# A change to a kernel

A Trainium2 kernel in Tile for eight cores. Each change is traced through the code before it is run; then its result is given, and at the end why.

## The inputs

From the reference program:

~~~python
D_MODEL = 1024
BATCH = 1
SEQ = 1024
DEPTH = 1
GRID_W = 64
CTX_LEN = 256
N_MIXERS = 2
M_HEADS = 4
M_DV = D_MODEL // M_HEADS
M_DK = M_DV // 2
M_CHUNK = 128
M_PROJ = 2 * M_HEADS * M_DK + 2 * M_HEADS * M_DV + 4 * M_HEADS
F_GROUPS = 8
F_GROUP_DIM = D_MODEL // F_GROUPS
FFN_DIM = 2816
CONV_W = 3
EPS = 1e-6
kernel_name = "hybrid_mlstm_fourier_dit_block"
_drawn_inputs = setup_float32
def setup_float32(seed: int = 0) -> dict:
    key = jax.random.key(0)
    ks = jax.random.split(key, 24)
    D, F = D_MODEL, FFN_DIM
    NA = (DEPTH + N_MIXERS - 1) // N_MIXERS
    NB = DEPTH // N_MIXERS
    nrm = jax.random.normal
    x = nrm(ks[0], (BATCH, SEQ, D), jnp.float32)
    c = nrm(ks[1], (BATCH, D), jnp.float32)
    ctx = nrm(ks[2], (BATCH, CTX_LEN, D), jnp.float32)
    c_ctx = nrm(ks[3], (D,), jnp.float32)
    ada_w = nrm(ks[4], (DEPTH, D, 6 * D), jnp.float32) * D ** -0.5
    ada_b = 0.02 * nrm(ks[5], (DEPTH, 6 * D), jnp.float32)
    pre_mix_g = 1.0 + 0.05 * nrm(ks[6], (DEPTH, D), jnp.float32)
    post_mix_g = 1.0 + 0.05 * nrm(ks[7], (DEPTH, D), jnp.float32)
    pre_ffn_g = 1.0 + 0.05 * nrm(ks[8], (DEPTH, D), jnp.float32)
    post_ffn_g = 1.0 + 0.05 * nrm(ks[9], (DEPTH, D), jnp.float32)
    ffn_up_w = nrm(ks[10], (DEPTH, D, 2 * F), jnp.float32) * D ** -0.5
    ffn_conv_w = nrm(ks[11], (DEPTH, CONV_W, F), jnp.float32) * CONV_W ** -0.5
    ffn_conv_b = 0.02 * nrm(ks[12], (DEPTH, F), jnp.float32)
    ffn_down_w = nrm(ks[13], (DEPTH, F, D), jnp.float32) * F ** -0.5
    m_in_w = nrm(ks[14], (NA, D, M_PROJ), jnp.float32) * D ** -0.5
    lin_b = 0.02 * nrm(ks[15], (NA, M_PROJ - 4 * M_HEADS), jnp.float32)
    f_base = jnp.linspace(3.0, 6.0, M_HEADS, dtype=jnp.float32)
    gn = 0.1 * nrm(ks[16], (NA, 4, M_HEADS), jnp.float32)
    gate_b = gn + jnp.stack([jnp.zeros_like(f_base), f_base, jnp.zeros_like(f_base), f_base])[None]
    m_in_b = jnp.concatenate([lin_b, gate_b.reshape(NA, 4 * M_HEADS)], axis=-1)
    m_norm_g = 1.0 + 0.05 * nrm(ks[17], (NA, M_HEADS * M_DV), jnp.float32)
    m_out_w = nrm(ks[18], (NA, M_HEADS * M_DV, D), jnp.float32) * (M_HEADS * M_DV) ** -0.5
    f_out_w = nrm(ks[19], (NB, D, D), jnp.float32) * D ** -0.5
    f_out_b = 0.02 * nrm(ks[20], (NB, D), jnp.float32)
    return {"x": x, "c": c, "ctx": ctx, "c_ctx": c_ctx,
            "ada_w": ada_w, "ada_b": ada_b,
            "pre_mix_g": pre_mix_g, "post_mix_g": post_mix_g,
            "pre_ffn_g": pre_ffn_g, "post_ffn_g": post_ffn_g,
            "ffn_up_w": ffn_up_w, "ffn_conv_w": ffn_conv_w, "ffn_conv_b": ffn_conv_b,
            "ffn_down_w": ffn_down_w,
            "m_in_w": m_in_w, "m_in_b": m_in_b, "m_norm_g": m_norm_g, "m_out_w": m_out_w,
            "f_out_w": f_out_w, "f_out_b": f_out_b}
def setup_float32(seed=0):
    import zlib
    import numpy as np
    out = dict(_drawn_inputs(seed))
    spreads = {}
    factors = {'ffn_conv_b': 7.751}
    for name, (base, spread) in spreads.items():
        noise = np.random.default_rng([zlib.crc32(name.encode()), seed]).standard_normal(out[name].shape)
        drawn = base * np.exp(spread * noise) if base else spread * noise
        out[name] = __import__('jax').numpy.asarray(drawn.astype(out[name].dtype))
    for name, factor in factors.items():
        out[name] = (out[name] * factor).astype(out[name].dtype)
    return out
def setup_inputs():
    return {k: jnp.asarray(v).astype(jnp.bfloat16) for k, v in setup_float32(0).items()}
~~~

## The kernel

This version passes the check below.

~~~python
import concourse.bass as bass
from concourse import libnrt, mybir
AX = ("core_a", "core_b", "hbm")
BF = mybir.dt.bfloat16
F32 = mybir.dt.float32
ACT = mybir.ActivationFunctionType
ALU = mybir.AluOpType
AXX = mybir.AxisListType.X
EPS = 1e-6
NEG = -1e30
def input_shard_spec():
    return {
        "c": (None, AX),
        "c_ctx": (AX,),
        "ada_w": (None, AX, None),
    }
def kernel(tc, ins, outs):
    nc = tc.nc
    out = outs[0]
    class Ordered:
        def __init__(self, engine):
            self.engine = engine
        def __getattr__(self, name):
            call = getattr(self.engine, name)
            def run(*args, **kw):
                done = call(*args, **kw)
                if hasattr(done, "ins"):
                    tc.keep_in_program_order(done)
                return done
            return run
    V, S, G, T, Y = (Ordered(e) for e in (nc.vector, nc.scalar, nc.gpsimd, nc.tensor, nc.sync))
    ds = bass.ds
    x, ctx = ins["x"], ins["ctx"]
    w_in, b_in = ins["m_in_w"], ins["m_in_b"]
    with tc.sbuf_pool(name="sb", bufs=1) as sb, tc.sbuf_pool(name="wk", bufs=4) as wk, tc.psum_pool(
        name="ps", bufs=6
    ) as psp, tc.psum_pool(name="pacc", bufs=1) as pacc:
        def ps(shape, dtype=F32):
            return psp.tile(shape, dtype, name="ps", tag="ps")
        def st(shape, dtype, name, tag=None):
            return sb.tile(shape, dtype, name=name, tag=tag or name)
        sync_dep = mybir.DependencyInfo(mybir.DependencyClass.Sync, mybir.DependencyReason.DATA)
        def after(ins_, first):
            tc.add_manual_dep(ins_.ins, first.ins.name, sync_dep, reason="hold")
            return ins_
        c2 = st([128, 2], BF, "c2")
        S.dma_start(out=c2[:, 0:1], in_=ins["c"][0].unsqueeze(1))
        S.dma_start(out=c2[:, 1:2], in_=ins["c_ctx"][:].unsqueeze(1))
        adaw = st([128, 6144], BF, "adaw")
        Y.dma_start(out=adaw[:, 0:2048], in_=ins["ada_w"][0, :, 0:2048])
        def rows(ap):
            return ap.rearrange("(a b) -> a b", b=128)
        vr = st([56, 128], BF, "vr")
        S.dma_start(out=vr[0:48, :], in_=rows(ins["ada_b"][0]))
        S.dma_start(out=vr[48:56, :], in_=rows(ins["pre_mix_g"][0]))
        S.preload_act_table_set("natural_log_exp_and_others")
        idf = st([128, 128], F32, "idf")
        G.memset(idf[:], 1.0)
        G.affine_select(out=idf[:], in_=idf[:], compare_op=ALU.is_equal, fill=0.0, base=0, pattern=[[-1, 128]], channel_multiplier=1)
        idb = st([128, 128], BF, "idb")
        G.tensor_copy(idb[:], idf[:])
        nidb = st([128, 128], BF, "nidb")
        onesf = st([128, 128], F32, "onesf")
        V.memset(onesf[:], 1.0)
        onesb = st([1, 128], BF, "onesb")
        V.memset(onesb[:], 1.0)
        mhalf = st([128, 6], F32, "mhalf")
        G.memset(mhalf[:], -0.5)
        stk = st([128, 3, 128], F32, "stk")
        V.memset(stk[:], 1.0)
        for a in range(3):
            sgn = 1 if a != 1 else -1
            G.affine_select(out=stk[:, a, :], in_=stk[:, a, :], compare_op=ALU.is_ge, fill=0.0, base=0, pattern=[[sgn, 128]], channel_multiplier=-sgn)
        G.tensor_scalar_mul(nidb[:], idf[:], -1.0)
        pid = nc.partition_id()
        hd = pid // 2
        par = pid % 2
        partner = hd * 2 + par * (-1) + 1
        xx = [st([128, 2, 2, 1024], BF, f"xx{n}", tag=f"w{n}") for n in range(3)]
        xt = [xx[i // 2][:, 0, i % 2] for i in range(6)]
        xs = [xx[i // 2][:, 1, i % 2] for i in range(6)]
        for i in range(4):
            Y.dma_start(
                out=xt[2 + i], in_=x[0, ds(128 * i + par * (512 + 128 * (3 - 2 * i)), 128), :]
            )
        def ctx_load(i):
            return dict(out=xt[i], in_=ctx[0, ds(128 * i + par * (128 * (1 - 2 * i)), 128), :])
        Y.dma_start(**ctx_load(0))
        vr1 = st([30, 128], BF, "vr1")
        vr2 = st([88, 128], BF, "vr2")
        w3 = w_in[0].rearrange("(k p) n -> p k n", p=128)
        gw16 = st([128, 8, 16], BF, "gw16")
        wkk = st([128, 8, 128], BF, "wkk")
        wq = st([128, 8, 128], BF, "wq")
        wv = st([128, 8, 260], BF, "wv")
        wo = st([128, 8, 256], BF, "wo")
        brow = st([1, 260], BF, "brow")
        b16 = st([1, 16], BF, "b16")
        tri = st([128, 2, 128], F32, "tri")
        msk = st([128, 2, 128], BF, "msk")
        G.tensor_copy(tri[:], stk[:, ds(par, 2), :])
        G.tensor_scalar(out=msk[:], in0=tri[:], scalar1=-1.0, scalar2=-NEG, op0=ALU.add, op1=ALU.mult)
        vv = st([128, 6, 257], BF, "vv")
        V.memset(vv[:, :, 256:257], 1.0)
        ex = st([128, 12], F32, "ex")
        V.memset(ex[:], 0.0)
        rm = st([128, 12], F32, "rm")
        V.memset(rm[:, 0:1], 0.0)
        V.memset(rm[:, 7:8], NEG)
        sq = st([128, 4, 5], F32, "sq")
        V.memset(sq[:], 0.0)
        def rsq(o, i, scale):
            G.tensor_scalar(out=o, in0=i, scalar1=scale, scalar2=EPS, op0=ALU.mult, op1=ALU.add)
            G.tensor_tensor(o, o, mhalf[:, 0 : o.shape[1]], op=ALU.pow)
        epsc = st([128, 1], F32, "epsc")
        V.memset(epsc[:], EPS)
        def rsa(o, i, scale):
            S.activation(o, i, ACT.Ln, scale=scale, bias=epsc[:])
            return S.activation(o, o, ACT.Exp, scale=-0.5)
        wout = [st([128, 4, 1024], BF, f"wout{i}", tag=f"w{9 + i}") for i in range(2)]
        xr = st([128, 1024], BF, "xr")
        u3 = ins["ffn_up_w"][0].rearrange("(k p) n -> p k n", p=128)
        d3 = ins["ffn_down_w"][0].rearrange("(f p) n -> p f n", p=128)
        pieces = [("u", q) for q in range(6)] + [("d", 0)]
        for g in (3, 4):
            pieces += [("u", 2 * g), ("u", 2 * g + 1), ("d", g - 2)]
        pieces += [("u", 10), ("d", 3), ("d", 4), ("d", 5)]
        slots = [f"w{i}" for i in (0, 1, 2, 3, 4, 5, 6, 7, 8, 9, 10, 0, 1, 2, 3, 4, 5)]
        fw = {}
        def load(n, gate=None):
            kind, q = pieces[n]
            t = st([128, 4096], BF, f"fw{n}", tag=slots[n])
            if kind == "u":
                v = t[:].rearrange("p (a k n) -> p a k n", a=2, k=8)
                d = [Y.dma_start(out=v[:, a], in_=u3[:, :, a * 2816 + q * 256 : a * 2816 + q * 256 + 256]) for a in range(2)]
            else:
                v = t[:].rearrange("p (f n) -> p f n", n=1024)
                d = [
                    Y.dma_start(out=v[:, 2 * h : 2 * h + 2], in_=d3[:, 4 * q + 2 * h : 4 * q + 2 * h + 2, :])
                    for h in range(2 if q < 5 else 1)
                ]
            if gate is not None:
                for i in d:
                    after(i, gate)
            fw[(kind, q)] = v
        adas = st([128, 96], F32, "adas")
        adr1 = st([128, 8, 32], F32, "adr1")
        adr2 = st([128, 8, 64], F32, "adr2")
        mx = st([128, 2], F32, "mx")
        mall = st([128, 8, 2], F32, "mall")
        stx = st([128, 258], BF, "stx")
        stall = st([128, 8, 258], BF, "stall")
        yT = st([128, 2, 512], BF, "yT")
        yall = st([128, 2, 8, 64], BF, "yall")
        V.memset(stx[:, 257:258], 0.0)
        fin = [st([128, 256], BF, f"fin{q}") for q in range(4)]
        fa = [st([128, 8, 512], BF, f"fa{h}") for h in range(2)]
        fq = [fa[q // 2][:].rearrange("p a b -> p (a b)")[:, (q % 2) * 2048 : (q % 2) * 2048 + 2048].rearrange("p (r n) -> p r n", n=256) for q in range(4)]
        with tc.collective(
            replica_groups=[list(range(8))],
            shared_outs=[adr1[:], adr2[:], mall[:], stall[:], yall[:], fa[0][:], fa[1][:]],
            sems=9,
        ) as cc:
            sems = list(cc.sems)
            def bcast(o, i, **kw):
                s = sems.pop(0)
                inc = cc.remote_dma_broadcast_einops(o, i, remote_sem=s, **kw)
                tc.keep_in_program_order(cc.last_trigger)
                cc.wait_inc(s, inc, acquire=[o])
            ce = st([128, 2], F32, "ce")
            S.activation(ce[:], c2[:], ACT.Exp, scale=-1.0)
            V.tensor_scalar_add(ce[:], ce[:], 1.0)
            V.reciprocal(ce[:], ce[:])
            csil = st([128, 2], BF, "csil")
            V.tensor_tensor(csil[:], c2[:], ce[:], op=ALU.mult)
            pv = pacc.tile([128, 56], BF, name="pv", tag="acc0")
            T.transpose(pv[:], vr[:], idb[0:56, 0:56])
            vt = st([128, 86], F32, "vt")
            S.copy(vt[:, 0:56], pv[:])
            pa = ps([128, 32])
            for ct in range(16):
                T.matmul(pa[:, 2 * ct : 2 * ct + 2], lhsT=adaw[:, ct * 128 : (ct + 1) * 128], rhs=csil[:], start=True, stop=True)
            b16v = b16[:].rearrange("p (g h) -> p g h", h=4)
            ad1 = V.tensor_copy(adas[:, 0:32], pa[:, 0:32])
            bcast(adr1[:], adas[:, 0:32], repeat="R p f -> S p R f")
            def held(**kw):
                after(Y.dma_start(**kw), ad1)
            held(out=gw16[:], in_=w3[:, :, 3072:3088])
            held(out=b16[:], in_=b_in[0:1, 3072:3088])
            held(out=brow[:, 0:256], in_=b_in[0:1, ds(hd * 256 + 1024, 256)])
            for h in range(2):
                held(out=wv[:, 4 * h : 4 * h + 4, 0:256], in_=w3[:, 4 * h : 4 * h + 4, ds(hd * 256 + 1024, 256)])
                if h == 0:
                    held(**ctx_load(1))
            held(out=wq[:], in_=w3[:, :, ds(hd * 128, 128)])
            held(out=vr1[28:30, :], in_=rows(b_in[0, ds(hd * 256 + 2048, 256)]))
            held(out=vr1[26:27, :], in_=b_in[0:1, ds(hd * 128, 128)])
            held(out=vr1[27:28, :], in_=b_in[0:1, ds(hd * 128 + 512, 128)])
            for row, name in [(0, "pre_ffn_g"), (8, "post_mix_g"), (16, "post_ffn_g")]:
                held(out=vr1[row : row + 8, :], in_=rows(ins[name][0]))
            held(out=vr1[24:26, :], in_=rows(ins["m_norm_g"][0, ds(hd * 256, 256)]))
            held(out=wkk[:], in_=w3[:, :, ds(hd * 128 + 512, 128)])
            held(out=xr[0:64, :], in_=x[0, ds(pid * 64, 64), :])
            held(out=xr[64:128, :], in_=x[0, ds(hd * (-128) + par * 64 + 896, 64), :])
            held(out=wo[:], in_=w3[:, :, ds(hd * 256 + 2048, 256)])
            held(out=vr2[0:66, :], in_=ins["ffn_conv_w"][0].rearrange("j (a b) -> (j a) b", b=128))
            held(out=vr2[66:88, :], in_=rows(ins["ffn_conv_b"][0]))
            wo3 = ins["m_out_w"][0].rearrange("(k p) n -> p k n", p=128)
            held(out=adaw[:, 2048:6144], in_=ins["ada_w"][0, :, 2048:6144])
            for i in range(2):
                held(out=wout[i][:], in_=wo3[:, 4 * i : 4 * i + 4, :])
            bb = st([128, 260], F32, "bb")
            def warm(n, rhs):
                p = ps([128, 512])
                for _ in range(n):
                    T.matmul(p[:, 0 : rhs.shape[1]], lhsT=idb[:], rhs=rhs, start=True, stop=True)
            warm(24, nidb[:])
            ss = st([128, 6], F32, "ss")
            rs = st([128, 6], F32, "rs")
            junk = st([128, 1024], BF, "junk")
            junk2 = st([128, 1024], BF, "junk2")
            def square(i, act):
                if act:
                    S.activation(junk[:], xt[i], ACT.Square, accum_out=ss[:, i : i + 1])
                else:
                    V.scalar_tensor_tensor(junk2[:], in0=xt[i], scalar=1.0, in1=xt[i], op0=ALU.mult, op1=ALU.mult, accum_out=ss[:, i : i + 1])
            dg = st([128, 6, 128], BF, "dg")
            def diags(lo):
                for i in (lo, lo + 1):
                    V.tensor_scalar_mul(dg[:, i, :], idb[:], rs[:, i : i + 1])
            def turn(o, i, k):
                T.matmul(o, lhsT=xt[i][:, k * 128 : (k + 1) * 128], rhs=dg[:, i, :], start=True, stop=True)
            def affine(o, i, a, b, act):
                if act:
                    return S.activation(o, i, ACT.Identity, scale=a, bias=b)
                else:
                    return V.tensor_scalar(out=o, in0=i, scalar1=a, scalar2=b, op0=ALU.mult, op1=ALU.add)
            hxT = st([128, 8, 768], BF, "hxT")
            mod = st([128, 48, 2], F32, "mod")
            B1 = st([128, 8, 2], F32, "B1")
            ng = st([128, 2], F32, "ng")
            bo = st([128, 2], F32, "bo")
            A1 = st([128, 8, 2], F32, "A1")
            square(2, True)
            square(3, False)
            rsa(rs[:, 2:4], ss[:, 2:4], 1.0 / 1024)
            square(4, True)
            square(5, False)
            rsa(rs[:, 4:6], ss[:, 4:6], 1.0 / 1024)
            diags(2)
            kk = (0, 1, 2, 5, 3, 6, 4, 7)
            ptx = {k: ps([128, 512]) for k in kk[:6]}
            for k in kk[6:]:
                ptx[k] = pacc.tile([128, 512], F32, name="ptx", tag=f"acc{kk.index(k) % 2}")
            for i in range(2):
                for k in kk:
                    turn(ptx[k][:, i * 128 : (i + 1) * 128], 2 + i, k)
            V.tensor_reduce(out=mod[:, 0:16, :].rearrange("p a b -> p (a b)"), in_=adr1[:].rearrange("p r f -> p f r"), axis=AXX, op=ALU.add)
            diags(4)
            for k in kk:
                for i in range(2, 4):
                    turn(ptx[k][:, i * 128 : (i + 1) * 128], 2 + i, k)
            for j in range(2):
                V.tensor_tensor(A1[:, :, j], mod[:, 8:16, j], vt[:, 8:16], op=ALU.add)
                V.scalar_tensor_tensor(A1[:, :, j], in0=A1[:, :, j], scalar=1.0, in1=vt[:, 48:56], op0=ALU.add, op1=ALU.mult)
                V.tensor_tensor(B1[:, :, j], mod[:, 0:8, j], vt[:, 0:8], op=ALU.add)
            square(0, True)
            for n, k in enumerate(kk):
                affine(hxT[:, k, 256:768], ptx[k][:], A1[:, k, 0:1], B1[:, k, 0:1], k > 4)
                if n == 3:
                    square(1, True)
                    rsa(rs[:, 0:2], ss[:, 0:2], 1.0 / 1024)
                    diags(0)
            G.tensor_copy(brow[:, 256:258].unsqueeze(2), b16v[:, ds(par * 2, 2), ds(hd, 1)])
            G.tensor_copy(brow[:, 258:260].unsqueeze(2), b16v[:, ds(par * (-2) + 2, 2), ds(hd, 1)])
            gwv = gw16[:].rearrange("p k (g h) -> p k g h", h=4)
            G.tensor_copy(wv[:, :, 256:258].unsqueeze(3), gwv[:, :, ds(par * 2, 2), ds(hd, 1)])
            G.tensor_copy(wv[:, :, 258:260].unsqueeze(3), gwv[:, :, ds(par * (-2) + 2, 2), ds(hd, 1)])
            lz = st([128, 2, 11], F32, "lz")
            V.memset(lz[:, :, 6:7], 0.0)
            li, z = lz[:, 0], lz[:, 1]
            def vmm(p, i, k, n):
                T.matmul(p[:], lhsT=hxT[:, k, i * 128 : (i + 1) * 128], rhs=wv[:, k, :], start=(n == 0), stop=(n == 7))
            def vevac(p, i):
                V.tensor_tensor(lz[:, :, i], p[:, 256:258], bb[:, 256:258], op=ALU.add)
                if i >= 2:
                    V.tensor_tensor(lz[:, :, 12 - i], p[:, 258:260], bb[:, 258:260], op=ALU.add)
                V.tensor_tensor(vv[:, i, 0:256], p[:, 0:256], bb[:, 0:256], op=ALU.add)
            p0, p1 = ps([128, 260]), ps([128, 260])
            pb = ps([128, 260])
            T.matmul(pb[:], lhsT=onesb[:], rhs=brow[:, 0:260], start=True, stop=True)
            ptc = [ps([128, 2, 256]) for i in range(2)] + [pacc.tile([128, 2, 256], F32, name="ptc", tag=f"acc{i}") for i in range(2)]
            for n, k in enumerate(kk):
                if n == 6:
                    for kc in range(4):
                        for i in range(2):
                            turn(ptc[kc // 2][:, kc % 2, i * 128 : (i + 1) * 128], i, kc)
                vmm(p0, 2, k, n)
                vmm(p1, 3, k, n)
            for k in range(4, 8):
                for i in range(2):
                    turn(ptc[k // 2][:, k % 2, i * 128 : (i + 1) * 128], i, k)
            S.copy(bb[:], pb[:])
            for k in (0, 2, 1, 3, 4, 5, 6, 7):
                affine(hxT[:, k, 0:256], ptc[k // 2][:, k % 2, :], A1[:, k, 1:2], B1[:, k, 1:2], k > 1)
            vevac(p0, 2)
            vevac(p1, 3)
            for i in (4, 5, 0, 1):
                p0 = ps([128, 260])
                for k in range(8):
                    vmm(p0, i, k, k)
                vevac(p0, i)
                if i == 5:
                    pv1 = ps([128, 30], BF)
                    T.transpose(pv1[:], vr1[:], idb[0:30, 0:30])
                    S.copy(vt[:, 56:86], pv1[:])
                    V.tensor_scalar_mul(ng[:], vt[:, 80:82], 0.5)
                    V.tensor_scalar_mul(bo[:], vt[:, 84:86], 0.5)
            qT = st([128, 512], BF, "qT")
            kT = st([128, 768], BF, "kT")
            sg = st([128, 2, 512], F32, "sg")
            def oproj(ct, p, ks):
                for k in ks:
                    T.matmul(p[:], lhsT=wo[:, k, ct * 128 : ct * 128 + 128], rhs=hxT[:, k, 256:768], start=(k == 0), stop=(k == 7))
            def gate(ct, p):
                S.activation(sg[:, ct], p[:], ACT.Tanh, scale=0.5, bias=bo[:, ct : ct + 1])
                return V.tensor_scalar(out=sg[:, ct], in0=sg[:, ct], scalar1=1.0, scalar2=ng[:, ct : ct + 1], op0=ALU.add, op1=ALU.mult)
            vt2 = st([128, 88], F32, "vt2")
            lf = st([128, 11], F32, "lf")
            V.scalar_tensor_tensor(lf[:], in0=z, scalar=-1.0, in1=z, op0=ALU.mult, op1=ALU.max)
            S.activation(lf[:], lf[:], ACT.Exp, scale=-1.0)
            ln = S.activation(lf[:], lf[:], ACT.Ln, bias=1.0)
            S.preload_act_table_set("exp_and_others")
            S.activation(junk[:], xr[:], ACT.Square, scale=1.0 / 32, accum_out=sq[:, 3, 0:1])
            V.scalar_tensor_tensor(lf[:], in0=z, scalar=0.0, in1=lf[:], op0=ALU.min, op1=ALU.subtract)
            V.tensor_tensor_scan(ex[:, 1:7], onesf[:, 0:6], lf[:, 0:6], 0.0, ALU.mult, ALU.add)
            V.tensor_tensor_scan(ex[:, 8:12], onesf[:, 0:4], lf[:, 7:11], 0.0, ALU.mult, ALU.add)
            pq = ps([128, 512])
            for k in range(8):
                T.matmul(pq[:], lhsT=wq[:, k, :], rhs=hxT[:, k, 256:768], start=(k == 0), stop=(k == 7))
            V.tensor_scalar(out=qT[:], in0=pq[:], scalar1=vt[:, 82:83], scalar2=128.0 ** -0.5, op0=ALU.add, op1=ALU.mult)
            pvt = ps([128, 88], BF)
            T.transpose(pvt[:], vr2[:], idb[0:88, 0:88])
            S.copy(vt2[:], pvt[:])
            pg = ps([128, 11])
            T.matmul(pg[:], lhsT=onesf[:], rhs=ex[:, 0:11], start=True, stop=False)
            T.matmul(pg[:, 0:6], lhsT=tri[:, 0, :], rhs=lf[:, 0:6], start=False, stop=False)
            T.matmul(pg[:, 7:11], lhsT=tri[:, 1, :], rhs=lf[:, 7:11], start=False, stop=True)
            Gs = st([128, 11], F32, "Gs")
            V.tensor_copy(Gs[:], pg[:])
            a10 = st([128, 11], F32, "a10")
            V.tensor_tensor(a10[:], li, Gs[:], op=ALU.subtract)
            ab = st([128, 11], BF, "ab")
            V.tensor_copy(ab[:], a10[:])
            abf = st([128, 11], F32, "abf")
            V.tensor_copy(abf[:], ab[:])
            pkc = ps([128, 256])
            for k in range(8):
                T.matmul(pkc[:], lhsT=wkk[:, k, :], rhs=hxT[:, k, 0:256], start=(k == 0), stop=(k == 7))
            S.activation(kT[:, 0:256], pkc[:], ACT.Identity, bias=vt[:, 83:84])
            pt = ps([11, 128])
            T.transpose(pt[:], abf[:], idf[:])
            tm = st([11, 1], F32, "tm")
            V.tensor_reduce(out=tm[:], in_=pt[:], axis=AXX, op=ALU.max)
            dm = st([128, 8], F32, "dm")
            def diag(d):
                pd = ps([128, 4, 128])
                for j in range(4):
                    col = 2 + j if d == 0 else 7 + j
                    T.matmul(pd[:, j, :], lhsT=ab[:, col : col + 1].to_broadcast([128, 128]), rhs=idb[:], start=True, stop=False)
                    T.matmul(pd[:, j, :], lhsT=idb[:], rhs=msk[:, 1 - d, :], start=False, stop=True)
                V.tensor_reduce(out=dm[:, 4 * d : 4 * d + 4], in_=pd[:], axis=AXX, op=ALU.max)
            diag(0)
            pm = ps([128, 11])
            T.matmul(pm[:], lhsT=tm[:].to_broadcast([11, 128]), rhs=idf[0:11, 0:11], start=True, stop=True)
            tms = st([128, 11], F32, "tms")
            V.tensor_copy(tms[:], pm[:])
            V.tensor_tensor_scan(rm[:, 1:7], tms[:, 0:6], tms[:, 0:6], 0.0, ALU.max, ALU.max)
            V.tensor_tensor_scan(rm[:, 8:12], tms[:, 7:11], tms[:, 7:11], NEG, ALU.max, ALU.max)
            M = st([128, 8], F32, "M")
            Mb = st([128, 8], BF, "Mb")
            V.tensor_tensor(mx[:, 0:1], Gs[:, 6:7], rm[:, 6:7], op=ALU.add)
            V.tensor_tensor(M[:, 0:4], dm[:, 0:4], rm[:, 2:6], op=ALU.max)
            mxi = V.tensor_copy(mx[:, 1:2], mx[:, 0:1])
            V.tensor_copy(Mb[:, 0:4], M[:, 0:4])
            nMe = st([128, 1], F32, "nMe")
            V.tensor_scalar_mul(nMe[:], rm[:, 6:7], -1.0)
            bcast(mall[:], mx[:], repeat="R p f -> S p R f")
            diag(1)
            ws = st([128, 6], F32, "ws")
            S.activation(ws[:], a10[:, 0:6], ACT.Exp, bias=nMe[:])
            V.tensor_tensor(M[:, 4:8], dm[:, 4:8], rm[:, 7:11], op=ALU.max)
            min_ = st([128, 2], F32, "min_")
            G.tensor_copy(min_[:], mall[:, ds(partner, 1), :].squeeze(1))
            G.tensor_scalar(out=Mb[:, 4:8], in0=M[:, 4:8], scalar1=min_[:, 0:1], scalar2=None, op0=ALU.max)
            for n in range(2):
                load(n, mxi)
            mv = st([128, 32], F32, "mv")
            A2 = st([128, 8], F32, "A2")
            pgc = st([128, 2, 8], BF, "pgc")
            pgb = st([128, 2, 1024], BF, "pgb")
            def ada_cols():
                V.tensor_reduce(out=mod[:, 16:48, :].rearrange("p a b -> p (a b)"), in_=adr2[:].rearrange("p r f -> p f r"), axis=AXX, op=ALU.add)
                V.tensor_tensor(mv[:], mod[:, 16:48, 0], vt[:, 16:48], op=ALU.add)
                V.scalar_tensor_tensor(A2[:], in0=mv[:, 16:24], scalar=1.0, in1=vt[:, 56:64], op0=ALU.add, op1=ALU.mult)
                V.tensor_tensor(pgc[:, 0, :], mv[:, 0:8], vt[:, 64:72], op=ALU.mult)
                V.tensor_tensor(pgc[:, 1, :], mv[:, 24:32], vt[:, 72:80], op=ALU.mult)
            def ada_rows(a):
                for hf in range(2):
                    p = ps([128, 4, 128])
                    for k in range(4):
                        kx = hf * 4 + k
                        T.matmul(p[:, k, :], lhsT=pgc[:, a, kx : kx + 1].to_broadcast([128, 128]), rhs=idb[:], start=True, stop=True)
                    S.copy(pgb[:, a, hf * 512 : (hf + 1) * 512], p[:].rearrange("p a b -> p (a b)"))
            Pn = [fa[0][:, i, :] for i in range(6)]
            Pf = [fa[1][:, i, :] for i in range(4)]
            def brow_mm(p, j, col, d, masked):
                T.matmul(p[:, j * 128 : (j + 1) * 128], lhsT=Mb[:, col : col + 1].to_broadcast([128, 128]), rhs=nidb[:], start=True, stop=not masked)
                if masked:
                    T.matmul(p[:, j * 128 : (j + 1) * 128], lhsT=idb[:], rhs=msk[:, d, :], start=False, stop=True)
            def score(i):
                pS = ps([128, 512])
                T.matmul(pS[:], lhsT=kT[:, i * 128 : (i + 1) * 128], rhs=qT[:], start=True, stop=True)
                return pS
            def near(i, pS, p):
                lo = max(0, i - 2) * 128
                E = wk.tile([128, 512], F32, name="E", tag="E")
                S.activation(E[:, lo:], p[:, lo:], ACT.Exp, bias=a10[:, i : i + 1])
                V.tensor_tensor(Pn[i][:, lo:], pS[:, lo:], E[:, lo:], op=ALU.mult)
            pk = ps([128, 512])
            def kmm(ks):
                for k in ks:
                    T.matmul(pk[:], lhsT=wkk[:, k, :], rhs=hxT[:, k, 256:768], start=(k == 0), stop=(k == 7))
            kmm(range(4))
            pbc = ps([128, 512])
            for j in range(4):
                brow_mm(pbc, j, j, 0, False)
            near(0, score(0), pbc)
            near(1, score(1), pbc)
            kmm(range(4, 8))
            S.activation(kT[:, 256:768], pk[:], ACT.Identity, bias=vt[:, 83:84])
            kw = st([128, 6, 128], BF, "kw")
            pkk = pacc.tile([128, 6, 128], BF, name="pkk", tag="acc0")
            pa2 = ps([128, 64])
            for ct in range(32):
                T.matmul(pa2[:, 2 * ct : 2 * ct + 2], lhsT=adaw[:, (16 + ct) * 128 : (17 + ct) * 128], rhs=csil[:], start=True, stop=True)
            S.copy(adas[:, 32:96], pa2[:])
            bcast(adr2[:], adas[:, 32:96], repeat="R p f -> S p R f")
            def state():
                pc = pacc.tile([128, 257], F32, name="pc", tag="acc1")
                for i in range(6):
                    T.matmul(pc[:], lhsT=kw[:, i, :], rhs=vv[:, i, :], start=(i == 0), stop=(i == 5))
                sx = V.tensor_copy(stx[:, 0:257], pc[:])
                bcast(stall[:], stx[:], repeat="R p f -> S p R f")
                for n in range(2, 5):
                    load(n, sx)
            t1 = fa[1][:, 4:8, :].bitcast(F32)
            hs = st([128, 4, 256], F32, "hs", tag="wv")
            hj = st([128, 256], BF, "hj")
            hss = st([128, 4], F32, "hss")
            hr = st([128, 4], F32, "hr")
            rn = st([128, 8], F32, "rn")
            yb = st([128, 4, 256], BF, "yb")
            Cin = st([128, 258], BF, "Cin")
            pns = []
            def floor(c, p):
                V.tensor_scalar(out=rn[:, c : c + 1], in0=p[:, 256:257], scalar1=-1.0, scalar2=fl[:, c : c + 1], op0=ALU.mult, op1=ALU.max)
            def pv_near(j):
                p = pacc.tile([128, 257], F32, name="pn", tag=f"acc{j}") if j < 2 else ps([128, 257])
                for i in range(3 + j):
                    T.matmul(p[:], lhsT=Pn[i][:, j * 128 : (j + 1) * 128], rhs=vv[:, i, :], start=(i == 0), stop=(i == 2 + j))
                floor(j, p)
                V.tensor_tensor(rn[:, j : j + 1], rn[:, j : j + 1], p[:, 256:257], op=ALU.max)
                pns.append(p)
            mt = st([128, 8], F32, "mt")
            fl = st([128, 8], F32, "fl")
            for o in range(4):
                pS = score(2 + o)
                p = ps([128, 512])
                for j in range(o, 4):
                    brow_mm(p, j, j, 0, j == o)
                near(2 + o, pS, p)
                if o == 0:
                    for i in range(6):
                        T.transpose(pkk[:, i, :], kT[:, i * 128 : (i + 1) * 128], idb[:])
                p = ps([128, 512])
                for j in range(o + 1):
                    brow_mm(p, j, 7 - j, 1, j == o)
                hi = (o + 1) * 128
                E = wk.tile([128, 512], F32, name="E", tag="E")
                S.activation(E[:, :hi], p[:, :hi], ACT.Exp, bias=a10[:, 10 - o : 11 - o])
                V.tensor_tensor(Pf[o][:, :hi], pS[:, :hi], E[:, :hi], op=ALU.mult)
                if o == 0:
                    for i in range(6):
                        V.tensor_scalar_mul(kw[:, i, :], pkk[:, i, :], ws[:, i : i + 1])
                if o == 1:
                    state()
                if o == 1:
                    V.tensor_tensor(mt[:, 0:4], Gs[:, 2:6], Mb[:, 0:4], op=ALU.add)
                    V.tensor_tensor(mt[:, 4:8], Gs[:, 7:11], Mb[:, 4:8], op=ALU.add)
                    S.activation(fl[:], mt[:], ACT.Exp, scale=-1.0)
                if o in (1, 2):
                    pv_near(o - 1)
            p = ps([128, 512])
            for j in range(4):
                brow_mm(p, j, 7 - j, 1, False)
            E = wk.tile([128, 512], F32, name="E", tag="E")
            S.activation(E[:], p[:], ACT.Exp, bias=min_[:, 0:1])
            qb = st([128, 512], BF, "qb")
            V.tensor_tensor(qb[:], qT[:], E[:], op=ALU.mult)
            G.tensor_copy(Cin[:], stall[:, ds(partner, 1), :].squeeze(1))
            pv_near(2)
            pv_near(3)
            V.reciprocal(rn[:, 0:4], rn[:, 0:4])
            for j in range(4):
                S.activation(t1[:, j, :], pns[j][:, 0:256], ACT.Copy, scale=rn[:, j : j + 1])
            pfs = [ps([128, 257]) for _ in range(4)]
            js = (3, 2, 1, 0)
            for n, j in enumerate(js):
                p = pfs[n]
                for i in range(j, 4):
                    T.matmul(p[:], lhsT=Pf[i][:, j * 128 : (j + 1) * 128], rhs=vv[:, 2 + i, :], start=(i == j), stop=False)
            for n, j in enumerate(js):
                T.matmul(pfs[n][:], lhsT=qb[:, j * 128 : (j + 1) * 128], rhs=Cin[:, 0:257], start=False, stop=True)
            po = [pacc.tile([128, 512], F32, name="po", tag=f"acc{i}") for i in range(2)]
            for n in range(4):
                floor(4 + n, pfs[n])
            for n in range(4):
                V.tensor_tensor(rn[:, 4 + n : 5 + n], rn[:, 4 + n : 5 + n], pfs[n][:, 256:257], op=ALU.max)
            V.reciprocal(rn[:, 4:8], rn[:, 4:8])
            py = [ps([128, 512], BF) for _ in range(2)]
            def turn_y(b):
                for n in (2 * b, 2 * b + 1):
                    j = js[n]
                    V.tensor_scalar_mul(yb[:, j, :], hs[:, n, :], hr[:, n : n + 1])
                    for ct in range(2):
                        T.transpose(py[ct][:, j * 128 : (j + 1) * 128], yb[:, j, ct * 128 : (ct + 1) * 128], idb[:])
            for b in range(2):
                for n in (2 * b, 2 * b + 1):
                    j = js[n]
                    V.scalar_tensor_tensor(hs[:, n, :], in0=pfs[n][:, 0:256], scalar=rn[:, 4 + n : 5 + n], in1=t1[:, j, :], op0=ALU.mult, op1=ALU.add)
                    S.activation(hj[:], hs[:, n, :], ACT.Square, accum_out=hss[:, n : n + 1])
                rsq(hr[:, 2 * b : 2 * b + 2], hss[:, 2 * b : 2 * b + 2], 1.0 / 256)
                if b == 0:
                    oproj(0, po[0], range(8))
                    th = S.activation(sg[:, 0], po[0][:], ACT.Tanh, scale=0.5, bias=bo[:, 0:1])
            V.tensor_scalar(out=sg[:, 0], in0=sg[:, 0], scalar1=1.0, scalar2=ng[:, 0:1], op0=ALU.add, op1=ALU.mult)
            oproj(1, po[1], range(8))
            turn_y(0)
            ada_cols()
            turn_y(1)
            gate(1, po[1])
            yi = V.tensor_tensor(yT[:, 0, :], sg[:, 0], py[0][:], op=ALU.mult)
            V.tensor_tensor(yT[:, 1, :], sg[:, 1], py[1][:], op=ALU.mult)
            ada_rows(0)
            ada_rows(1)
            bcast(yall[:], yT[:], rearrange="R p c (S t) -> S p c R t")
            S.preload_act_table_set("natural_log_exp_and_others")
            for n in range(5, 9):
                load(n, yi)
            warm(3, yT[:, 0, :])
            u = st([128, 1024], F32, "u", tag="hxT")
            xg = st([128, 1024], F32, "xg", tag="wv")
            for h in range(2):
                sl = slice(h * 512, h * 512 + 512)
                V.scalar_tensor_tensor(xg[:, sl], in0=xr[:, sl], scalar=2.0 / 1024, in1=pgb[:, 0, sl], op0=ALU.mult, op1=ALU.mult)
            x1 = st([128, 1024], F32, "x1", tag="sg")
            cuts = [slice(0, 256), slice(256, 512), slice(512, 768), slice(768, 896), slice(896, 1024)]
            Y2 = 1.0 / 32
            for c, sl in enumerate(cuts):
                w = sl.stop - sl.start
                p = ps([128, w])
                n = 0
                for hh in range(4):
                    for ct in range(2):
                        T.matmul(p[:], lhsT=yall[:, ct, 2 * hh : 2 * hh + 2, :].rearrange("p r t -> p (r t)"), rhs=wout[hh // 2][:, (2 * hh + ct) % 4, sl], start=(n == 0), stop=(n == 7))
                        n += 1
                V.tensor_tensor(u[:, sl], p[:], pgb[:, 0, sl], op=ALU.mult)
                S.activation(junk[:, sl], p[:], ACT.Square, scale=Y2, accum_out=sq[:, 0, c : c + 1])
                V.scalar_tensor_tensor(junk2[:, sl], in0=p[:], scalar=1.0, in1=xg[:, sl], op0=ALU.mult, op1=ALU.mult, accum_out=sq[:, 2, c : c + 1])
                if c < 4:
                    S.activation(junk[:, sl], u[:, sl], ACT.Square, scale=Y2, accum_out=sq[:, 1, c : c + 1])
                else:
                    V.scalar_tensor_tensor(junk2[:, sl], in0=u[:, sl], scalar=Y2 * Y2, in1=u[:, sl], op0=ALU.mult, op1=ALU.mult, accum_out=sq[:, 1, c : c + 1])
            for n in range(9, 17):
                load(n)
            warm(14, yT[:, 1, :])
            sm = st([128, 4], F32, "sm")
            V.tensor_reduce(out=sm[:], in_=sq[:], axis=AXX, op=ALU.add)
            r1 = st([128, 1], F32, "r1")
            rsa(r1[:], sm[:, 0:1], 1.0)
            xe = st([128, 1], F32, "xe")
            V.tensor_scalar_add(xe[:], sm[:, 3:4], EPS)
            r2 = st([128, 1], F32, "r2")
            S.activation(r2[:], sm[:, 1:2], ACT.Identity, scale=r1[:], bias=sm[:, 2:3])
            S.activation(r2[:], r2[:], ACT.Ln, scale=r1[:], bias=xe[:])
            S.activation(r2[:], r2[:], ACT.Exp, scale=-0.5)
            dr = st([128, 128], BF, "dr")
            S.activation(dr[:], idb[:], ACT.Copy, scale=r2[:])
            xn = st([128, 1024], BF, "xn", tag="junk2")
            hx2T = st([128, 8, 128], BF, "hx2T")
            ph = [ps([128, 4, 128]) for _ in range(2)]
            for hf in range(2):
                sl = slice(hf * 512, (hf + 1) * 512)
                V.scalar_tensor_tensor(xn[:, sl], in0=u[:, sl], scalar=r1[:], in1=xr[:, sl], op0=ALU.mult, op1=ALU.add)
                for k in range(4):
                    T.matmul(ph[hf][:, k, :], lhsT=xn[:, (4 * hf + k) * 128 : (4 * hf + k + 1) * 128], rhs=dr[:], start=True, stop=True)
            warm(2, yT[:, 1, :])
            ko = (0, 4, 1, 5, 2, 6, 3, 7)
            for kx in ko:
                affine(hx2T[:, kx, :], ph[kx // 4][:, kx % 4, :], A2[:, kx : kx + 1], mv[:, 8 + kx : 9 + kx], kx // 4)
            S.preload_act_table_set("silu_and_others")
            for hf in range(2):
                sl = slice(hf * 512, (hf + 1) * 512)
                V.scalar_tensor_tensor(x1[:, sl], in0=u[:, sl], scalar=r1[:], in1=xr[:, sl], op0=ALU.mult, op1=ALU.add)
            actT = st([128, 22, 128], BF, "actT")
            dcut = [slice(0, 512), slice(512, 896), slice(896, 1024)]
            acc = [pacc.tile([128, w], F32, name="acc", tag=f"acc{i}") for i, w in enumerate((512, 384))]
            def up(g):
                pg_ = ps([128, 2, 2, 64])
                pu = ps([128, 2, 128])
                w = fw[("u", g)]
                def umm(f, a, k, n):
                    o = pg_[:, f].rearrange("p r t -> p (r t)") if a else pu[:, f]
                    T.matmul(o, lhsT=w[:, a, k, f * 128 : f * 128 + 128], rhs=hx2T[:, k, :], start=(n == 0), stop=(n == 7))
                for a in (1, 0):
                    for f in range(2):
                        for n, k in enumerate(ko):
                            umm(f, a, k, n)
                tg = wk.tile([128, 2, 2, 64], F32, name="tg", tag="E")
                for f in range(2):
                    ft = 2 * g + f
                    S.activation(tg[:, f], pg_[:, f], ACT.Identity, scale=vt2[:, 22 + ft : 23 + ft], bias=vt2[:, 66 + ft : 67 + ft])
                for f in range(2):
                    ft = 2 * g + f
                    V.scalar_tensor_tensor(tg[:, f, :, 1:64], in0=pg_[:, f, :, 0:63], scalar=vt2[:, ft : ft + 1], in1=tg[:, f, :, 1:64], op0=ALU.mult, op1=ALU.add)
                for f in range(2):
                    ft = 2 * g + f
                    V.scalar_tensor_tensor(tg[:, f, :, 0:63], in0=pg_[:, f, :, 1:64], scalar=vt2[:, 44 + ft : 45 + ft], in1=tg[:, f, :, 0:63], op0=ALU.mult, op1=ALU.add)
                sv = wk.tile([128, 2, 128], F32, name="sv", tag="E")
                S.activation(sv[:], tg[:].rearrange("p f r t -> p f (r t)"), ACT.Silu)
                V.tensor_tensor(actT[:, 2 * g : 2 * g + 2, :], sv[:], pu[:], op=ALU.mult)
            def down(fts, cs):
                for c in cs:
                    for ft in fts:
                        T.matmul(acc[c][:], lhsT=actT[:, ft, :], rhs=fw[("d", ft // 4)][:, ft % 4, dcut[c]], start=(ft == 0), stop=(ft == 21))
            for g in range(11):
                up(g)
                if g >= 4 and g % 2 == 0:
                    down(range(2 * g - 8, 2 * g - 4), (0, 1))
            S.preload_act_table_set("natural_log_exp_and_others")
            acc.append(ps([128, 128]))
            down(range(16, 20), (0,))
            down(range(20), (2,))
            down(range(16, 20), (1,))
            for c in range(3):
                down(range(20, 22), (c,))
            sq3 = st([128, 3], F32, "sq3")
            se = st([128, 1], F32, "se")
            r3 = st([128, 1], F32, "r3")
            u2 = st([128, 1024], F32, "u2", tag="hxT")
            for c, sl in enumerate(dcut):
                if c == 2:
                    V.scalar_tensor_tensor(se[:], in0=sq3[:, 0:1], scalar=EPS, in1=sq3[:, 1:2], op0=ALU.add, op1=ALU.add)
                S.activation(junk[:, sl], acc[c][:], ACT.Square, scale=Y2, accum_out=sq3[:, c : c + 1])
                V.tensor_tensor(u2[:, sl], acc[c][:], pgb[:, 1, sl], op=ALU.mult)
            S.activation(r3[:], sq3[:, 2:3], ACT.Ln, bias=se[:])
            S.activation(r3[:], r3[:], ACT.Exp, scale=-0.5)
            for q in range(4):
                V.scalar_tensor_tensor(fin[q][:], in0=u2[:, q * 256 : (q + 1) * 256], scalar=r3[:], in1=x1[:, q * 256 : (q + 1) * 256], op0=ALU.mult, op1=ALU.add)
            phys = libnrt.logical_to_physical_core_id
            mask = libnrt.get_dma_mask_from_physical
            for arm in tc.SwitchCoreId([mybir.EngineType.Pool, mybir.EngineType.SP], n=128):
                rank = arm.logical % 8
                base = arm.logical - rank
                dst = phys(base)
                to = libnrt.PhysicalAddress.from_phys(dst)
                head, par_ = rank // 2, rank % 2
                slots_ = (rank, 2 * (3 - head) + par_)
                for q in range(4):
                    for b in range(2):
                        pp = slice(64 * b, 64 * b + 64)
                        cc.remote_dma(
                            fq[q][pp, slots_[b], :],
                            fin[q][pp, :],
                            remote_sem=sems[q],
                            pid=to.pnc,
                            routing_id=to.rid,
                            dma_engine_mask=mask(arm.pa.phys, dst),
                        )
                if rank == 0:
                    total = 2 * sum(bin(mask(phys(base + r), dst)).count("1") for r in range(8))
                    for q in range(4):
                        cc.wait_inc(sems[q], total, acquire=[fq[q]])
                        for b in range(2):
                            nc.sync.dma_start(
                                out=out[0, 512 * b : 512 * b + 512, 256 * q : 256 * q + 256].rearrange("(r t) n -> t r n", t=64),
                                in_=fq[q][64 * b : 64 * b + 64],
                            )
~~~

## The check

Each version is built for the chip and then run in the instruction-level simulator with its race detector on. The run must end, and the outputs must be finite and agree with the reference within bounds. A version can fail by a data race, a semaphore race, a deadlock, NaN or inf, wrong values, a read of memory that it has not written, or a refusal by the build. The simulator fills memory that was never written with NaN and refuses most reads of bytes that still belong to an earlier tile. Tile gives a tile its slot at its first write; tiles of one tag take their slots in the order in which the code first writes them, while other ready work may be reordered; a deadlock over slots is found when the kernel is built.

## Change 1, to the kernel above

~~~diff
--- before.py
+++ after.py
@@ -64,8 +64,6 @@
         V.memset(onesf[:], 1.0)
         onesb = st([1, 128], BF, "onesb")
         V.memset(onesb[:], 1.0)
-        mhalf = st([128, 6], F32, "mhalf")
-        G.memset(mhalf[:], -0.5)
         stk = st([128, 3, 128], F32, "stk")
         V.memset(stk[:], 1.0)
         for a in range(3):
@@ -109,9 +107,6 @@
         V.memset(rm[:, 7:8], NEG)
         sq = st([128, 4, 5], F32, "sq")
         V.memset(sq[:], 0.0)
-        def rsq(o, i, scale):
-            G.tensor_scalar(out=o, in0=i, scalar1=scale, scalar2=EPS, op0=ALU.mult, op1=ALU.add)
-            G.tensor_tensor(o, o, mhalf[:, 0 : o.shape[1]], op=ALU.pow)
         epsc = st([128, 1], F32, "epsc")
         V.memset(epsc[:], EPS)
         def rsa(o, i, scale):
@@ -159,7 +154,7 @@
         with tc.collective(
             replica_groups=[list(range(8))],
             shared_outs=[adr1[:], adr2[:], mall[:], stall[:], yall[:], fa[0][:], fa[1][:]],
-            sems=9,
+            sems=10,
         ) as cc:
             sems = list(cc.sems)
             def bcast(o, i, **kw):
@@ -400,11 +395,15 @@
             pgc = st([128, 2, 8], BF, "pgc")
             pgb = st([128, 2, 1024], BF, "pgb")
             def ada_cols():
-                V.tensor_reduce(out=mod[:, 16:48, :].rearrange("p a b -> p (a b)"), in_=adr2[:].rearrange("p r f -> p f r"), axis=AXX, op=ALU.add)
-                V.tensor_tensor(mv[:], mod[:, 16:48, 0], vt[:, 16:48], op=ALU.add)
-                V.scalar_tensor_tensor(A2[:], in0=mv[:, 16:24], scalar=1.0, in1=vt[:, 56:64], op0=ALU.add, op1=ALU.mult)
-                V.tensor_tensor(pgc[:, 0, :], mv[:, 0:8], vt[:, 64:72], op=ALU.mult)
-                V.tensor_tensor(pgc[:, 1, :], mv[:, 24:32], vt[:, 72:80], op=ALU.mult)
+                a4 = adr2[:].rearrange("p r (f j) -> p r f j", j=2)[:, :, :, 0]
+                G.tensor_tensor(a4[:, 0:4], a4[:, 0:4], a4[:, 4:8], op=ALU.add)
+                G.tensor_tensor(a4[:, 0:2], a4[:, 0:2], a4[:, 2:4], op=ALU.add)
+                G.tensor_tensor(a4[:, 0], a4[:, 0], a4[:, 1], op=ALU.add)
+                G.tensor_tensor(mv[:], a4[:, 0], vt[:, 16:48], op=ALU.add)
+                G.tensor_tensor(pgc[:, 0, :], mv[:, 0:8], vt[:, 64:72], op=ALU.mult)
+                G.tensor_tensor(pgc[:, 1, :], mv[:, 24:32], vt[:, 72:80], op=ALU.mult)
+                G.tensor_tensor(A2[:], mv[:, 16:24], vt[:, 56:64], op=ALU.mult)
+                G.tensor_tensor(A2[:], A2[:], vt[:, 56:64], op=ALU.add)
             def ada_rows(a):
                 for hf in range(2):
                     p = ps([128, 4, 128])
@@ -490,10 +489,10 @@
                 E = wk.tile([128, 512], F32, name="E", tag="E")
                 S.activation(E[:, :hi], p[:, :hi], ACT.Exp, bias=a10[:, 10 - o : 11 - o])
                 V.tensor_tensor(Pf[o][:, :hi], pS[:, :hi], E[:, :hi], op=ALU.mult)
-                if o == 0:
+                if o == 1:
                     for i in range(6):
-                        V.tensor_scalar_mul(kw[:, i, :], pkk[:, i, :], ws[:, i : i + 1])
-                if o == 1:
+                        S.activation(kw[:, i, :], pkk[:, i, :], ACT.Copy, scale=ws[:, i : i + 1])
+                if o == 2:
                     state()
                 if o == 1:
                     V.tensor_tensor(mt[:, 0:4], Gs[:, 2:6], Mb[:, 0:4], op=ALU.add)
@@ -509,10 +508,11 @@
             qb = st([128, 512], BF, "qb")
             V.tensor_tensor(qb[:], qT[:], E[:], op=ALU.mult)
             G.tensor_copy(Cin[:], stall[:, ds(partner, 1), :].squeeze(1))
+            ada_cols()
             pv_near(2)
             pv_near(3)
             V.reciprocal(rn[:, 0:4], rn[:, 0:4])
-            for j in range(4):
+            for j in (3, 2, 1, 0):
                 S.activation(t1[:, j, :], pns[j][:, 0:256], ACT.Copy, scale=rn[:, j : j + 1])
             pfs = [ps([128, 257]) for _ in range(4)]
             js = (3, 2, 1, 0)
@@ -539,15 +539,14 @@
                 for n in (2 * b, 2 * b + 1):
                     j = js[n]
                     V.scalar_tensor_tensor(hs[:, n, :], in0=pfs[n][:, 0:256], scalar=rn[:, 4 + n : 5 + n], in1=t1[:, j, :], op0=ALU.mult, op1=ALU.add)
-                    S.activation(hj[:], hs[:, n, :], ACT.Square, accum_out=hss[:, n : n + 1])
-                rsq(hr[:, 2 * b : 2 * b + 2], hss[:, 2 * b : 2 * b + 2], 1.0 / 256)
+                    S.activation(hj[:], hs[:, n, :], ACT.Square, scale=1.0 / 16, accum_out=hss[:, n : n + 1])
+                G.tensor_scalar(out=hr[:, 2 * b : 2 * b + 2], in0=hss[:, 2 * b : 2 * b + 2], scalar1=EPS, scalar2=-0.5, op0=ALU.add, op1=ALU.pow)
                 if b == 0:
                     oproj(0, po[0], range(8))
                     th = S.activation(sg[:, 0], po[0][:], ACT.Tanh, scale=0.5, bias=bo[:, 0:1])
             V.tensor_scalar(out=sg[:, 0], in0=sg[:, 0], scalar1=1.0, scalar2=ng[:, 0:1], op0=ALU.add, op1=ALU.mult)
             oproj(1, po[1], range(8))
             turn_y(0)
-            ada_cols()
             turn_y(1)
             gate(1, po[1])
             yi = V.tensor_tensor(yT[:, 0, :], sg[:, 0], py[0][:], op=ALU.mult)
@@ -576,15 +575,15 @@
                         T.matmul(p[:], lhsT=yall[:, ct, 2 * hh : 2 * hh + 2, :].rearrange("p r t -> p (r t)"), rhs=wout[hh // 2][:, (2 * hh + ct) % 4, sl], start=(n == 0), stop=(n == 7))
                         n += 1
                 V.tensor_tensor(u[:, sl], p[:], pgb[:, 0, sl], op=ALU.mult)
+                V.scalar_tensor_tensor(junk2[:, sl], in0=p[:], scalar=1.0, in1=xg[:, sl], op0=ALU.mult, op1=ALU.mult, accum_out=sq[:, 2, c : c + 1])
                 S.activation(junk[:, sl], p[:], ACT.Square, scale=Y2, accum_out=sq[:, 0, c : c + 1])
-                V.scalar_tensor_tensor(junk2[:, sl], in0=p[:], scalar=1.0, in1=xg[:, sl], op0=ALU.mult, op1=ALU.mult, accum_out=sq[:, 2, c : c + 1])
                 if c < 4:
                     S.activation(junk[:, sl], u[:, sl], ACT.Square, scale=Y2, accum_out=sq[:, 1, c : c + 1])
                 else:
                     V.scalar_tensor_tensor(junk2[:, sl], in0=u[:, sl], scalar=Y2 * Y2, in1=u[:, sl], op0=ALU.mult, op1=ALU.mult, accum_out=sq[:, 1, c : c + 1])
             for n in range(9, 17):
                 load(n)
-            warm(14, yT[:, 1, :])
+            warm(17, yT[:, 1, :])
             sm = st([128, 4], F32, "sm")
             V.tensor_reduce(out=sm[:], in_=sq[:], axis=AXX, op=ALU.add)
             r1 = st([128, 1], F32, "r1")
@@ -623,10 +622,9 @@
                 def umm(f, a, k, n):
                     o = pg_[:, f].rearrange("p r t -> p (r t)") if a else pu[:, f]
                     T.matmul(o, lhsT=w[:, a, k, f * 128 : f * 128 + 128], rhs=hx2T[:, k, :], start=(n == 0), stop=(n == 7))
-                for a in (1, 0):
-                    for f in range(2):
-                        for n, k in enumerate(ko):
-                            umm(f, a, k, n)
+                order_ = [(a, f, n) for a in (1, 0) for f in range(2) for n in range(8)]
+                for a, f, n in sorted(order_, key=lambda e: e[2]) if g == 0 else order_:
+                    umm(f, a, ko[n], n)
                 tg = wk.tile([128, 2, 2, 64], F32, name="tg", tag="E")
                 for f in range(2):
                     ft = 2 * g + f
@@ -650,11 +648,9 @@
                     down(range(2 * g - 8, 2 * g - 4), (0, 1))
             S.preload_act_table_set("natural_log_exp_and_others")
             acc.append(ps([128, 128]))
-            down(range(16, 20), (0,))
-            down(range(20), (2,))
-            down(range(16, 20), (1,))
-            for c in range(3):
-                down(range(20, 22), (c,))
+            down(range(16, 22), (0,))
+            down(range(16, 22), (1,))
+            down(range(22), (2,))
             sq3 = st([128, 3], F32, "sq3")
             se = st([128, 1], F32, "se")
             r3 = st([128, 1], F32, "r3")
@@ -683,16 +679,19 @@
                         cc.remote_dma(
                             fq[q][pp, slots_[b], :],
                             fin[q][pp, :],
-                            remote_sem=sems[q],
+                            remote_sem=sems[q + b if q == 0 else q + 1],
                             pid=to.pnc,
                             routing_id=to.rid,
                             dma_engine_mask=mask(arm.pa.phys, dst),
                         )
                 if rank == 0:
-                    total = 2 * sum(bin(mask(phys(base + r), dst)).count("1") for r in range(8))
+                    total = sum(bin(mask(phys(base + r), dst)).count("1") for r in range(8))
                     for q in range(4):
-                        cc.wait_inc(sems[q], total, acquire=[fq[q]])
+                        if q > 0:
+                            cc.wait_inc(sems[q + 1], 2 * total, acquire=[fq[q]])
                         for b in range(2):
+                            if q == 0:
+                                cc.wait_inc(sems[b], total, acquire=[fq[0][64 * b : 64 * b + 64]])
                             nc.sync.dma_start(
                                 out=out[0, 512 * b : 512 * b + 512, 256 * q : 256 * q + 256].rearrange("(r t) n -> t r n", t=64),
                                 in_=fq[q][64 * b : 64 * b + 64],
~~~

### Trace

**Step 1. Hunks in order.**
- `mhalf` and its memset go; `rsq` goes.
- `sems=9` becomes `sems=10`.
- `ada_cols` moves from V to G, summing `adr2` in place through a strided view `a4` and writing `mv`, `pgc`, `A2`; `mod[:, 16:48]` is no longer written.
- The `kw` scaling goes from V at `o == 0` to S at `o == 1` (reads `pkk`, tag acc0); `state()` goes from `o == 1` to `o == 2` (tag acc1).
- The `ada_cols()` call moves up behind the `Cin` copy; the `t1` loop runs 3..0.
- `hss` gains scale 1/16; `hr` comes from one G `tensor_scalar` with `pow`.
- The `junk2` product goes ahead of the S square; `warm(14)` becomes `warm(17)`.
- In `up`, the matmul order for `g == 0` is sorted by `n` (`pg_`, `pu`, tag ps).
- The tail `down` calls are regrouped.
- The final gather uses five semaphores, with split waits on `fq[0]`.

**Step 2. Removed names.** `rsq` was called only for `hr`, and `mhalf` was read only by `rsq`. Both uses are gone. `mod[:, 16:48]` was read only inside the old `ada_cols`. Nothing is left reading unwritten bytes.

**Step 3. `ada_cols` arithmetic.** `adas[:, 32:96]` holds 32 column tiles with two vectors each, so index `2*f + j` and the view `"p r (f j) -> p r f j"` agree; `j = 0` is the `c` vector, as in `mod[:, 16:48, 0]`. The tree adds ranks 0-3 with 4-7, then 0-1 with 2-3, then 0 with 1: all eight. `mv` adds `vt[:, 16:48]`, as before. `A2 = mv*g + g` equals `(mv + 1)*g`. All operands are SBUF, so the rule that GpSimd has no PSUM port is respected. Each in-place add has output equal to its first input elementwise, and the second input is disjoint.

Can a remote write still land in `adr2` during these adds? The broadcast ends in `cc.wait_inc(s, inc, acquire=[o])`, and each core broadcasts into it once. The adds follow that acquire. `vt[:, 56:80]` is written by `S.copy(vt[:, 56:86], pv1[:])` long before.

**Step 4. acc0 and acc1.** acc0 first writes run `pkk` (o = 0), `pn` for j = 0 (o = 1, at the end), then `po[0]`. The six S reads of `pkk` stand before `pv_near(0)` in o = 1, so `pn` waits on S, and S waits on T transposes issued in o = 0. There is no cycle. acc1: at o = 2 `state()` writes `pc`, V copies it to `stx`, then `pv_near(1)` takes the bank. T waits on V's copy, which waits only on the `pc` matmuls. `kw` at o = 1 precedes its use at o = 2. `ws` was written before the loop. ScalarE may read bf16 in PSUM, and `Copy` with a pointer scale is the form of `t1`.

**Step 5. ps slots near `pfs`.** Live tiles are `pn` 2, `pn` 3 and four `pfs`: six of six. `py` takes the slots of `pn` 2 and 3 after their `t1` reads. Reversing the loop frees 3 and 2 first; `po` needs `pn` 0 and 1, read last. S runs all four before any `hj`, and none of them needs `po` or `py`. This closes without a cycle.

**Step 6. `hr`.** Square with scale 1/16 sums `h²/256`, the mean over 256. Then `(mean + EPS) ** -0.5` matches the old two instructions. Whether GpSimd takes `pow` as a second scalar op, the Trainium skill does not say; the operands are fp32 SBUF.

**Step 7. Square reorder, warm.** Two V reads and an S read of the same `p` remain; each `accum_out` column is distinct. At c = 4 both `junk2` writes are on V. The three added warm matmuls overwrite one scratch bank that nobody reads.

**Step 8. `up(0)`, facts.** `pg_ = ps([128, 2, 2, 64])` is 256 fp32 = 1024 bytes, in a single bank; `f = 0` holds columns 0-127 and `f = 1` holds 128-255. `pu` is likewise one bank. For g = 0, `sorted(order_, key=lambda e: e[2])` is stable, so the order is:
- n = 0: (1,0), (1,1), (0,0), (0,1), all with `start=True`.
- n = 1: the same four with `start=False`; so on up to n = 7 with `stop=True`.

`T` is an `Ordered` engine, so this order is what TensorE executes.

**Step 9. `up(0)`, written bits.** Does the second start disturb the first group? The Trainium skill's PSUM page states that a first matmul clears the written bits over the whole 2 KiB bank in the quadrants it writes, and that a later matmul without the flag overwrites where the bit is clear. M = 128 touches all four quadrants.

In `pg_`:
- (1,0), n = 0: columns 0-127 hold the k = 0 product, bits set.
- (1,1), n = 0: all bits of the bank cleared, columns 128-255 written and set. The data of 0-127 stays, but its bits are now clear.
- (1,0), n = 1, k = `ko[1]` = 4: bits clear, so it overwrites; the k = 0 product is lost.
- (1,1), n = 1: bits set, so it adds.
- n = 4 (k = 2) and n = 7 (k = 7): both add.

So `f = 0` sums seven of the eight k tiles, while `f = 1` is right. `pu` loses k = 0 for `f = 0` in the same way. The old loops finished all eight n of one f before the next f started, so the clear was harmless there.

**Step 10. Size.** Channel tile ft = 0, 128 of 2816 channels, has gate and up values lacking 1/8 of the contraction: about 0.35 relative error in each, roughly half in the product. Over the FFN output that is about 0.5·sqrt(1/22) ≈ 0.1 relative, and the post-norm keeps that ratio. It reaches every output element through `actT[:, 0, :]`, scaled by the gate `pgb[:, 1]`. The values stay finite. The check's bounds are not printed, but this is far above bf16 rounding.

**Step 11. `down` tail.** Tiles 0-15 for c = 0, 1 come at g = 4, 6, 8, 10 with start at ft 0; 16-21 follow. `acc[2]` runs 0-21. Three tiles, three banks: complete and not interleaved within a bank.

**Step 12. Gather.** Five broadcasts pop five of ten semaphores, leaving indices 0-4. q = 0 uses 0 and 1 by b; q = 1, 2, 3 use 2, 3, 4. Each of semaphores 0 and 1 receives one DMA per core, `total`; the others receive two, `2 * total`. Each `fq[0]` half is acquired before the DMA that reads it. The counts agree.

**Step 13. Forecast.** The slot, semaphore and GpSimd changes hold. The interleaved starts in `up(0)` lose a term on every schedule, since T keeps program order. A smaller possibility is that a builder or simulator check refuses the second open group. The forecast is finite but wrong values.

Verdict before the run: it gives wrong values (chance of passing: 5 in 100).

### Result

The version was refused by the build.

~~~text
AssertionError: tensor_scalar on nc.gpsimd: op0=add and op1=pow must each be one of bypass, add, subtract, mult, max, min, is_equal, is_gt, is_ge, is_le, is_lt, the Pool engine's TENSOR_SCALAR op set (neuron-cc: NCC_IXCG966 "Instruction engine check failed (Pool)"; a bit-vector op pair is a Vector-engine-only form there, NCC_IBIR766). not_equal and the bit-vector ops run on nc.vector.tensor_scalar; divide, pow, mod and abs_max on neither engine's tensor_scalar
~~~

## Trying a fix

The message refuses a Pool `tensor_scalar` whose pair is op0=add, op1=pow; `pow` is outside its list. Only the changed `hr` line pairs these. The refusal stops the build at its first call, b = 0; b = 1 repeats it. Step 6 left this open. The passing kernel raised to -0.5 by a Pool `tensor_tensor` with `mhalf`, which the change removed. A repair needs an allowed add, then that form; the 1/16 scale stays. The message also says VectorE's `tensor_scalar` lacks `pow`, so moving engines does not help. The other Pool `tensor_scalar` calls use listed ops. Behind this, the fault of step 9 stands: four starts in two banks. Sorting by `f`, then `n`, keeps `a` interleaved across `pg_` and `pu` and leaves one open group per bank.

~~~diff
--- before.py
+++ after.py
@@ -65,4 +65,6 @@
         onesb = st([1, 128], BF, "onesb")
         V.memset(onesb[:], 1.0)
+        mhalf = st([128, 6], F32, "mhalf")
+        G.memset(mhalf[:], -0.5)
         stk = st([128, 3, 128], F32, "stk")
         V.memset(stk[:], 1.0)
@@ -541,5 +543,6 @@
                     V.scalar_tensor_tensor(hs[:, n, :], in0=pfs[n][:, 0:256], scalar=rn[:, 4 + n : 5 + n], in1=t1[:, j, :], op0=ALU.mult, op1=ALU.add)
                     S.activation(hj[:], hs[:, n, :], ACT.Square, scale=1.0 / 16, accum_out=hss[:, n : n + 1])
-                G.tensor_scalar(out=hr[:, 2 * b : 2 * b + 2], in0=hss[:, 2 * b : 2 * b + 2], scalar1=EPS, scalar2=-0.5, op0=ALU.add, op1=ALU.pow)
+                G.tensor_scalar(out=hr[:, 2 * b : 2 * b + 2], in0=hss[:, 2 * b : 2 * b + 2], scalar1=EPS, scalar2=None, op0=ALU.add)
+                G.tensor_tensor(hr[:, 2 * b : 2 * b + 2], hr[:, 2 * b : 2 * b + 2], mhalf[:, 0:2], op=ALU.pow)
                 if b == 0:
                     oproj(0, po[0], range(8))
@@ -624,5 +627,5 @@
                     T.matmul(o, lhsT=w[:, a, k, f * 128 : f * 128 + 128], rhs=hx2T[:, k, :], start=(n == 0), stop=(n == 7))
                 order_ = [(a, f, n) for a in (1, 0) for f in range(2) for n in range(8)]
-                for a, f, n in sorted(order_, key=lambda e: e[2]) if g == 0 else order_:
+                for a, f, n in sorted(order_, key=lambda e: (e[1], e[2])) if g == 0 else order_:
                     umm(f, a, ko[n], n)
                 tg = wk.tile([128, 2, 2, 64], F32, name="tg", tag="E")
~~~

Both Pool forms already stood in the passing kernel, and the value is still (mean + EPS) to the power -0.5. `mhalf` takes back 24 bytes per partition that the passing kernel had. In `up(0)` each f = 0 group ends before the f = 1 start clears the bits of its bank, so all eight k products are kept. What remains is a refusal or race in the strided in-place sums of `adr2` or in the split gather; their counts agree, so a pass is likely. Chance of passing: 84 in 100.

The patched version passed the check.

The run confirms that the build takes the Pool power through `tensor_tensor` and that the values agree with the reference; it was in the simulator, not on a chip. The patch cures the refusal, at the cost of `mhalf` and a second Pool instruction for `hr`. In `up(0)` the interleaving across `f` is given up, while the one across `a` stays. No run tested the sort hunk alone, so its need rests on step 9.

## Why change 1 failed

The deciding rule comes from the message: on Pool, both ops of a `tensor_scalar` must be in that instruction's own op set, and pow is not in it. No schedule or data value plays a part. Before the change the helper `rsq` kept within the rule: its `tensor_scalar` used mult and add, and the power had an instruction of its own, with the exponent as a tensor.

On a chip. The build refuses this version, so no program exists and nothing reaches a chip.

The trace in hindsight. Step 6 checked the arithmetic of `hr` but left open whether Pool takes pow there. Step 13 is the false step, for it counted that question as settled: "The slot, semaphore and GpSimd changes hold." Its forecast and the verdict, finite but wrong values, also missed the outcome, and the refusal that it allowed for concerned the second open group, not pow. The printed code held the warning: the deleted `rsq` spent a whole tile, `mhalf`, and a second instruction on the power, and no line of the passing kernel uses pow in a `tensor_scalar`. That shows where to doubt; the op list itself appears only in the message.

Steps 8 to 10 named a second fault, the interleaved starts in `up(0)`. By the Trainium skill's PSUM page it is real, but no run showed it: the build stopped first, and the patched version no longer has it. There the sort goes by `f` and then `n`, so all eight n of `f == 0` finish in `pg_` and in `pu` before `f == 1` starts in either bank.

To carry over. When a change puts a new op into a Pool `tensor_scalar`, by fusing two instructions or otherwise, check each op against that instruction's own op set; pow accepted in `tensor_tensor` says nothing about `tensor_scalar`. A helper that kept a constant tile for the exponent is a reason to leave that question open.
